# A change to a kernel

A Trainium2 kernel in Tile. Each change is traced through the code before it is run; then its result is given, and at the end why.

## The inputs

From the reference program:

~~~python
D_MODEL = 2048
BATCH = 1
SEQ = 512
DEPTH = 2
HEAD_DIM = 128
N_HEADS_A = D_MODEL // HEAD_DIM
N_KV_A = 4
ROT_DIM = HEAD_DIM // 4
IDX_HEADS = 16
IDX_DIM = 64
IDX_ROT = IDX_DIM // 4
TOPK_MAX = 256
N_HEADS_B = D_MODEL // HEAD_DIM
N_KV_B = 4
BLOCK_Q = 128
PLE_DIM = 256
ROPE_THETA = 500000.0
LN_EPS = 1e-5
N_A_LAYERS = DEPTH // 2
N_B_LAYERS = DEPTH - N_A_LAYERS
ALPHA = (2.0 * DEPTH) ** 0.25
BETA = (8.0 * DEPTH) ** -0.25
WIDTH_A = N_HEADS_A * HEAD_DIM
KVW_A = N_KV_A * HEAD_DIM
SPLITS_A = tuple(int(c) for c in np.cumsum([WIDTH_A, KVW_A, KVW_A, WIDTH_A, IDX_HEADS * IDX_DIM, IDX_DIM]))
COLS_A = WIDTH_A + 2 * KVW_A + WIDTH_A + IDX_HEADS * IDX_DIM + IDX_DIM + IDX_HEADS
WIDTH_B = N_HEADS_B * HEAD_DIM
KVW_B = N_KV_B * HEAD_DIM
kernel_name = "yoco_dsa_stickbreaking_deepnorm_ple"
_drawn_inputs = setup_inputs
def setup_inputs(seed: int = 0) -> dict:
    key = jax.random.key(seed)
    ks = jax.random.split(key, 12)
    nrm = jax.random.normal
    x = nrm(ks[0], (BATCH, SEQ, D_MODEL), jnp.float32)
    p = nrm(ks[1], (DEPTH, BATCH, SEQ, PLE_DIM), jnp.float32)
    positions = jnp.broadcast_to(jnp.arange(SEQ, dtype=jnp.int32)[None, :], (BATCH, SEQ))
    w_in_a = nrm(ks[2], (N_A_LAYERS, D_MODEL, COLS_A), jnp.float32) * D_MODEL ** -0.5
    w_o_a = nrm(ks[3], (N_A_LAYERS, WIDTH_A, D_MODEL), jnp.float32) * (WIDTH_A ** -0.5 * BETA)
    w_kv_b = nrm(ks[4], (D_MODEL, 2 * KVW_B), jnp.float32) * D_MODEL ** -0.5
    w_in_b = nrm(ks[5], (N_B_LAYERS, D_MODEL, 2 * WIDTH_B), jnp.float32) * D_MODEL ** -0.5
    w_o_b = nrm(ks[6], (N_B_LAYERS, WIDTH_B, D_MODEL), jnp.float32) * (WIDTH_B ** -0.5 * BETA)
    ln_g = 1.0 + 0.02 * nrm(ks[7], (DEPTH, D_MODEL), jnp.float32)
    ln_b = 0.02 * nrm(ks[8], (DEPTH, D_MODEL), jnp.float32)
    w_ple = nrm(ks[9], (DEPTH, PLE_DIM, D_MODEL), jnp.float32) * PLE_DIM ** -0.5
    w_ple_gate = nrm(ks[10], (DEPTH, D_MODEL, D_MODEL), jnp.float32) * D_MODEL ** -0.5
    return {"x": x, "p": p, "positions": positions, "w_in_a": w_in_a, "w_o_a": w_o_a,
            "w_kv_b": w_kv_b, "w_in_b": w_in_b, "w_o_b": w_o_b, "ln_g": ln_g, "ln_b": ln_b,
            "w_ple": w_ple, "w_ple_gate": w_ple_gate}
def setup_inputs(seed=0):
    import zlib
    import numpy as np
    out = dict(_drawn_inputs(seed))
    spreads = {}
    factors = {}
    for name, (base, spread) in spreads.items():
        noise = np.random.default_rng([zlib.crc32(name.encode()), seed]).standard_normal(out[name].shape)
        drawn = base * np.exp(spread * noise) if base else spread * noise
        out[name] = __import__('jax').numpy.asarray(drawn.astype(out[name].dtype))
    for name, factor in factors.items():
        out[name] = (out[name] * factor).astype(out[name].dtype)
    return out
~~~

## The kernel

This version passes the check below. Parts that the changes do not touch are left out, as marked.

~~~python
import math
from collections import deque
from contextlib import ExitStack
import concourse.bass as bass
import concourse.tile as tile
from concourse import mybir
from concourse._compat import with_exitstack
from concourse.masks import make_identity
F32 = mybir.dt.float32
F32R = mybir.dt.float32r
I32 = mybir.dt.int32
AF = mybir.ActivationFunctionType
# ... lines 13 to 15 left out
T = 512
H = T // 2
D = 2048
NK = D // 128
NSEL = 128
ALPHA = 4.0 ** 0.25
# ... lines 22 to 37 left out
def run(gen):
    for _ in gen:
        pass
def steps(gen, n):
    for _ in range(n):
        next(gen, None)
# ... lines 44 to 75 left out
):
    nc = tc.nc
    pe = nc.tensor
    pinned = [False]
# ... lines 80 to 94 left out
    top = ctx.enter_context(tc.tile_pool(name="top", bufs=1))
    dram = ctx.enter_context(tc.tile_pool(name="dram", bufs=1, space=DRAM))
    psum = ctx.enter_context(tc.tile_pool(name="psum", bufs=1, space=PSUM))
    ctx.enter_context(tc.manual_schedule(engines={nc.tensor.engine}))
    def bank(i, name="ps"):
        return psum.tile([128, 512], F32, name=name, tag=f"bank{i}")
    def split(hi, lo, src, eng=dve):
        act.activation(hi, src, AF.Copy)
        eng.tensor_tensor(lo, src, hi.bitcast(F32), ALU.subtract)
# ... lines 104 to 113 left out
    XH = [top.tile([128, T], F32R, name=f"xh{k}") for k in range(NK)]
    XL = [top.tile([128, T], F32R, name=f"xl{k}") for k in range(NK)]
    F = [top.tile([128, 4, T], F32, name=f"f{c}") for c in range(4)]
    def fblock(n):
        return F[n // 4][:, n % 4]
    dve.memset(fblock(0), 0.0)
    dve.tensor_copy(XL[15], fblock(0))
    spun = bank(7, "spun")
    for _ in range(6):
        pe.matmul(spun, XL[15][:, :128], XL[15], start=True, stop=True)
    def plain(kb):
        return XH[kb], XL[kb]
    units = []
    def add_job(src, c0, n=512, nk=NK, strassen=False):
        if n <= 128:
            units.extend((src.rearrange("(k p) n -> p k n", p=128)[:, k : k + 8, c0 : c0 + n],) for k in (0, 8))
# ... lines 130 to 156 stand in the diff
                continue
            if len(unit) == 1:
                _, k, n = unit[0].shape
            else:
                k, n = 2, unit[-1]
            raw = raw.rearrange("p a n -> p (a n)")[:, : k * n].rearrange("p (k n) -> p k n", k=k)
            if len(unit) == 1:
                nc.sync.dma_start(raw, unit[0])
            else:
                src, a, b, c0, n = unit
                rows = src.rearrange("(k p) n -> p k n", p=128)
                step = b - a
                if sent[0] < 2:
                    halves.extend((raw[:, i], rows[:, a + i * step, c0 : c0 + n]) for i in range(2))
                    if len(halves) == 4:
                        for n in (0, 2, 1, 3):
                            nc.sync.dma_start(*halves[n])
                else:
                    nc.sync.dma_start(raw, rows[:, a : b + 1 : step, c0 : c0 + n])
            raws.append(raw)
            sent[0] += 1
        return raws.popleft()
    class Ahead:
        def __init__(self, items, n):
            self.items, self.n, self.waiting = items, n, deque()
        def prime(self):
            while len(self.waiting) < self.n:
                it = next(self.items, None)
                if it is None:
                    break
                self.waiting.append(it)
            return self
        def __next__(self):
            self.prime()
            it = next(self.items, None)
            if it is not None:
# ... lines 193 to 199 stand in the diff
                for k in range(0, nk, 4):
                    if k % 8 == 0:
                        raw = next_raw()
                    parts = weight_parts()
                    four = [w[:, : 4 * n].rearrange("p (k n) -> p k n", k=4) for w in parts]
                    split(*four, raw[:, k % 8 : k % 8 + 4])
                    yield from zip(*([w[:, a] for a in range(4)] for w in four))
                continue
            for _ in range(nk // 2):
                raw = next_raw()
                for a in range(2):
                    wh, wl = weight_parts()
                    split(wh[:, :n], wl[:, :n], raw[:, a])
                    yield wh, wl
    def first_items():
        for k2 in range(NK // 2):
# ... lines 216 to 219 left out
            for c in range(2):
                raw = next_raw()
                for a in range(2):
                    wh, wl = weight_parts()
# ... lines 224 to 232 left out
    def plain_stream(*jobs):
        return Ahead(plain_items(jobs), 2)
    def gemm_w(items, get, banks, n=512, order=range(NK)):
        for i, kb in enumerate(order):
            wh, wl = next(items)
            x = get(kb)
            for j, out in enumerate(banks):
                a, b = j * 128, min(n, (j + 1) * 128)
                mm3(out[: b - a], (wh[:, a:b], wl[:, a:b]), x, i == 0, i == len(order) - 1)
                yield
    PAIRED = [(c, k) for k in range(4) for c in (0, 1)] + [(c, k) for c in (0, 1) for k in range(4, 8)]
    def gemm_two(items, get, two):
        for c, k2 in PAIRED:
            for kb in (2 * k2, 2 * k2 + 1):
                wh, wl = next(items)
# ... lines 248 to 251 left out
    def gemm_x(items, get, banks):
        for kb in range(NK):
            w = next(items)
            xh, xl = get(kb)
            for t, out in enumerate(banks):
                s = slice(t * 128, (t + 1) * 128)
                mm3(out, (xh[:, s], xl[:, s]), w, kb == 0, kb == NK - 1)
                yield
    bg = deque()
    def paced(fn, *args):
        was, pinned[0] = pinned[0], True
        fn(*args)
        pinned[0] = was
    def one():
        paced(bg.popleft())
    def pumped(gen, every=1):
        for i, _ in enumerate(gen):
            if bg and i % every == 0:
                one()
            yield
# ... lines 272 to 285 stand in the diff
                cols = slice(j * 128, (j + 1) * 128)
                q = tuple(w.rearrange("p (b c) -> p b c", b=5) for w in weight_parts(640))
                t = tuple(wp.tile([128, 2, 128], F32R, name=n, tag=n, bufs=3) for n in ("sh", "sl"))
                split(*q, raw[:, :, cols])
                split(*t, st[:, :, cols])
                if j and u:
                    ready = prepare()
# ... lines 293 to 302 stand in the diff
            b11, t1 = ((XH[k][:, s], XL[k][:, s]) for s in (slice(0, H), slice(H, T)))
            b21, b22 = ((XH[k + 8][:, s], XL[k + 8][:, s]) for s in (slice(0, H), slice(H, T)))
            t2, t3, t4 = ((C3[k][0][:, i], C3[k][1][:, i]) for i in range(3))
            for j in range(rows):
                pinned[0] = k == j == 0
                a11, a22, a12, s1, s2, s3, s4 = next(items)
                pinned[0] = False
                terms = ((a11, b11), (a12, b21), (s2, t2), (s3, t3), (s1, t1), (s4, b22), (a22, t4))
                for i, (a, b) in enumerate(terms):
                    first, final = (j == 0, j == 1) if rows == 2 else (i % 2 == 0, i % 2 == 1 or i == 6)
                    mm3(M[i][:, j], a, b, k == 0 and first, k == NK // 2 - 1 and final)
                    yield
    def quarter(x, i, j0=0, rows=2):
# ... lines 316 to 324 stand in the diff
        act.activation(c21, m7, AF.Copy)
        act.activation(c12, m5, AF.Copy)
        dve.tensor_tensor(c11, m2, u, ALU.add)
        dve.tensor_tensor(u, m6, u, ALU.subtract)
        pinned[0] = False
        def onto(c, a, b, op):
            dve.tensor_tensor(c, a, b, op)
        def rest():
            dve.tensor_tensor(c22, c12, c21, ALU.subtract)
            dve.tensor_tensor(c12, m3, c12, ALU.subtract)
            dve.tensor_tensor(c21, m4, c21, ALU.add)
        paced(rest)
        last = ((c12, c12, u, ALU.subtract), (c21, u, c21, ALU.subtract), (c22, c22, u, ALU.add))
        return [lambda ops=ops: onto(*ops) for ops in last]
    def combine_last(wp, M, dst):
        m1, m2, m6, m7, m5, m3, m4 = M
        u = wp.tile([128, 2, H], F32, name="u", tag="u", bufs=1)
        c11, c22, c12, c21 = (dst(i) for i in range(4))
        pinned[0] = True
        act.activation(u, m1, AF.Copy)
        for out, a, b, op in (
            (c11, m2, u, ALU.add),
            (u, m6, u, ALU.subtract),
            (c21, u, m7, ALU.subtract),
# ... lines 349 to 354 stand in the diff
        pinned[0] = False
    def build_plain(k):
        for n in (k, k + 8):
            split(*plain(n), fblock(n))
    def stream_sums(k, tf, t1, C3):
        x0, x1 = fblock(k), fblock(k + 8)
        b21, b22 = x1[:, 0:H], x1[:, H:T]
        def sums():
            dve.tensor_tensor(t1, x0[:, H:T], x0[:, 0:H], ALU.subtract)
            dve.tensor_tensor(tf[:, 1], b22, x0[:, H:T], ALU.subtract)
            dve.tensor_tensor(tf[:, 0], b22, t1, ALU.subtract)
            dve.tensor_tensor(tf[:, 2], tf[:, 0], b21, ALU.subtract)
        return [sums, lambda: split(*C3[k], tf)]
    def turn_first(k, t1):
        split(XH[k][:, H:T], XL[k][:, H:T], t1)
    def first_chunk(gemm, TF, T1, C3, stream):
        for k in range(8):
            if k < 7:
                if k > 0:
                    paced(build_plain, k + 1)
            else:
                items = stream().prime()
            steps(gemm, 4)
            if k < 4:
                for piece in stream_sums(k + 4, TF[k % 2], T1[k + 4], C3):
                    paced(piece)
                    steps(gemm, 2)
            else:
                steps(gemm, 4)
            if k:
                paced(turn_first, k - 1, T1[k - 1])
        run(gemm)
        turn_first(7, T1[7])
        return items
    def c3_tiles(wp, ks):
        return [tuple(wp.tile([128, 3, H], F32R, name=f"c3{s}{k}") for s in "hl") for k in ks]
    PAIRS = [n for k in range(8) for n in (k, k + 8)]
    for k in range(8):
        units.append((xT, 2 * k, 2 * k + 1, 0, T))
        units.extend((w_in_a, 2 * k, 2 * k + 1, c, 512) for c in (C_IQ, C_K))
    add_job(w_in_a, C_IK, 80)
    add_job(w_in_a, C_IQ + 512)
    add_job(w_in_a, C_V)
    for g in range(4):
        add_job(w_in_a, C_Q + g * 512)
    for g in range(4):
        add_job(w_in_a, C_G + g * 512)
    PARTS = [512, 512, 512, 256, 256]
    LAST_PARTS = [512, 512, 512, 256, 128, 128]
    def add_parts(src, parts, first=0):
        for i, n in enumerate(parts):
# ... lines 406 to 419 stand in the diff
    x2 = dram.tile([D, T], F32, name="x2")
    for k in (4, 5, 6, None, 7, None, 0, 1, 2, 3):
        if k is None:
            first = 4 * (units[-1][1] == 14)
            units.append((x2.rearrange("(k p) t -> p k t", p=128)[:, first : first + 4, H:T],))
        else:
            units.append((w_in_b, 2 * k, 2 * k + 1, D, 512))
    for g in range(1, 4):
        add_job(w_in_b, D + g * 512)
    add_finish(1, w_o_b)
    def rope_tables(wk, Ct, St, inv, sgn, posf):
        ang = wk.tile([128, T], F32, name="ang", tag="ang", bufs=2)
        kk = wk.tile([128, T], F32, name="kk", tag="kk", bufs=2)
        magic = 12582912.0
# ... lines 434 to 453 left out
    def spare(name, first=4):
# ... lines 455 to 466 left out
    def all_items():
        yield from first_items()
        yield from plain_items([(80, NK), *[(512, NK)] * 10])
    items = Ahead(all_items(), 2)
# ... lines 471 to 485 left out
    late = slice(NSEL, T)
# ... lines 487 to 529 left out
    banks = late_banks((4, 5, 6, 7))
    kbanks = mm_banks("k")
    gemm = first_pair((banks, kbanks))
    steps(gemm, 32)
    gemm = pumped(gemm, 2)
# ... lines 535 to 540 left out
    ps = bank(4, "ik")
    run(pumped(gemm_w(items, plain, [ps], 80)))
    drain()
# ... lines 544 to 555 left out
    banks = late_banks(range(4))
    gemm = gemm_w(items, late_plain, banks)
    steps(gemm, 24)
    pt = bank(5, "iwt")
# ... lines 560 to 586 left out
    banks = [bank(b, "v") for b in (4, 5, 6, 7)]
    interleave(index_scores(), 48, pumped(gemm_x(items, plain, banks)), 40, lead=22)
    drain()
# ... lines 590 to 592 left out
    K = [tuple(pkv.tile([128, T], F32R, name=f"k{s}{g}") for s in "hl") for g in range(4)]
    V = [tuple(pkv.tile([128, 512], F32R, name=f"v{s}{t}") for s in "hl") for t in range(4)]
    def split_queries(g):
        Q = []
        for h in range(4):
            q = tuple(pkv.tile([128, T], F32R, name=f"q{s}", tag=f"q{s}", bufs=4) for s in "hl")
# ... lines 599 to 609 left out
        bg.append(lambda g=g: rope(KF[g]))
        bg.append(lambda g=g: split(*K[g], KF[g]))
    def topk(i):
# ... lines 613 to 615 left out
        def first():
            dve.max(m8, am[i])
            dve.match_replace(wk, m8, am[i], GONE)
        def more():
# ... lines 620 to 626 left out
        bg.append(lambda i=i: bg.extendleft(reversed(topk(i))))
# ... lines 628 to 630 left out
        banks = [bank(b + 4 * (g % 2), "q") for b in range(4)]
# ... lines 632 to 636 left out
    drain()
    Q = split_queries(0)
# ... lines 639 to 643 left out
    def attend(g, Q):
        d = slice(g * 128, (g + 1) * 128)
        P = {}
        def scores(i):
# ... lines 648 to 651 left out
            for h in range(4):
                ps = spare("s")
                mm3(ps[:, :w], [q[:, s] for q in Q[h]], [k[:, :w] for k in K[g]], True, True)
                p = P[i][:, h, :w]
                mx, nm, rs, ri = (sm[:, h, j : j + 1] for j in range(4))
# ... lines 657 to 662 left out
        def apply(i):
            po = bank(7, "o")
            ready = []
            def values(kb, parts):
                mm3(po, [v[:, d] for v in V[kb]], parts, kb == 0, kb == i)
            for kb in range(i + 1):
                pt = spare("pt")
                for h in range(4):
                    pe.transpose(pt[:, h * 128 : (h + 1) * 128], P[i][:, h, kb * 128 : (kb + 1) * 128], ident)
                parts = tuple(pb.tile([128, 512], F32R, name=f"p{x}", tag=f"p{x}", bufs=2) for x in "hl")
                split(*parts, pt)
                yield
                if ready:
                    values(*ready.pop())
# ... lines 677 to 683 stand in the diff
            yield from merge(*([scores(i + 1)] if i < 3 else []), apply(i))
    for g in range(4):
        banks = mm_banks("g")
        interleave(attend(g, Q), 36, gemm_w(items, plain, banks), 50 - 6 * (g == 0), lead=8 + 6 * (g == 0))
        if g < 3:
            Q = split_queries(g + 1)
        for h in range(4):
            sg = pb.tile([128, T], F32, name="sg", tag="sg", bufs=2)
            act.activation(sg, banks[h], AF.Silu)
            dve.tensor_tensor(F[g][:, h], F[g][:, h], sg, ALU.mult)
    pb_.close()
    pkv_.close()
    pa_.close()
# ... lines 697 to 716 stand in the diff
            h, l = parts
            ps = bank(b, "sum")
            pe.matmul(ps, neg, h, start=True, stop=False)
            steps(between, 1)
            pe.matmul(ps, neg, l, start=False, stop=True)
            return ps
        def square(n):
# ... lines 724 to 807 stand in the diff
        q_parts = parts_of(Qs)
        def embed(c, where):
            banks = [bank(b, "pe") for b in where]
# ... lines 811 to 834 stand in the diff
        gitems = plain_stream(*[(n, NK) for n in parts]).prime()
        def normalise(n):
            y = fblock(n)
            if n:
                centre_block(n)
            dve.tensor_tensor(y, y, rs, ALU.mult)
            affine = dict(bias=lnc[:, 1, layer, n : n + 1], scale=lnc[:, 0, layer, n : n + 1])
            hi, lo = plain(n)
            act.activation(hi, y, AF.Identity, **affine)
            act.activation(y, y, AF.Identity, **affine)
            dve.tensor_tensor(lo, y, hi.bitcast(F32), ALU.subtract)
        normalise(0)
        run(fourth)
        two = [[bank(b, f"g{c}") for b in where] for c, where in enumerate(((6, 7, 0, 1), (2, 3, 4, 5)))]
        gemm = gemm_two(gitems, plain, two)
        for k in range(1, NK):
# ... lines 851 to 856 stand in the diff
        with tc.tile_pool(name=f"pe{layer}", bufs=1, side="right") as ep:
            def gated(n, b, t=slice(0, T)):
                sg = ep.tile([128, T], F32, name="sg", tag="sg", bufs=4)[:, t]
                act.activation(sg, b[:, t], AF.Sigmoid)
                dve.tensor_tensor(sg, sg, E[n][:, t], ALU.mult)
                dve.tensor_tensor(fblock(n)[:, t], fblock(n)[:, t], sg, ALU.add)
            def store(n, k, t=slice(0, T)):
                rows = last[n * 128 : (n + k) * 128, t].rearrange("(j p) t -> p j t", p=128)
                nc.sync.dma_start(rows, F[n // 4][:, n % 4 : n % 4 + k, t])
            def close(n, b):
                for t in (slice(0, H), slice(H, T)):
                    gated(n, b, t)
                    store(n, 1, t)
            first = 0
# ... lines 871 to 874 left out
            for c, (n, where) in enumerate(plan):
# ... lines 876 to 897 left out
                drain()
            drain()
# ... lines 900 to 902 left out
    TF, T1, C3 = [], [], []
    shared = []
    def first_sums(E8):
        shared.extend(E8)
        C3.extend(c3_tiles(ps_.enter_context(tc.tile_pool(name="sp0", bufs=1)), range(4)))
        flat, first = (e.rearrange("p n t -> p (n t)") for e in E8)
# ... lines 909 to 915 left out
        kitems.prime()
    pk_, pv_ = ExitStack(), ExitStack()
    finish_layer(0, xT, x2, (pk_, pv_), first_sums, first_blocks)
    def restore(raw, k):
        split(XH[k][:, H:T], XL[k][:, H:T], raw[:, k % 4])
    def gate_items():
        for k, n in ((0, 6), (4, 2)):
            yield from plain_items([(512, n)])
            raw = next_raw()
            bg.extend(lambda raw=raw, k=k: restore(raw, k) for k in range(k, k + 4))
        yield from plain_items([(512, 8), *[(512, NK)] * 3])
    with ps_:
        sp = ps_.enter_context(tc.tile_pool(name="sp1", bufs=1))
        C3.extend(c3_tiles(sp, range(4, 8)))
# ... lines 930 to 936 stand in the diff
            s = slice(t * 128, (t + 1) * 128)
            ps = bank(2, "vt")
            for g in range(4):
                pe.transpose(ps[:, g * 128 : (g + 1) * 128], Vf[:, g, s], ident)
            act.activation(Vf[:, :, s], ps.rearrange("p (g d) -> p g d", g=4), AF.Copy)
        for n, dst in enumerate((Vf, *F)):
            M = product_banks(4 - n)
            gemm = pumped(gemm_s(items, C3, M), 8)
            if n == 1:
                steps(gemm, 40)
                for t in range(4):
                    steps(gemm, 16)
                    turn_values(t)
            run(gemm)
            drain()
            if n == 4:
                items = Ahead(gate_items(), 2).prime()
# ... lines 954 to 957 left out
    pc = pc_.enter_context(tc.tile_pool(name="pc", bufs=1))
    K, Q = {}, {}
    V = [tuple(pc.tile([128, 4, 128], F32R, name=f"v{s}{t}") for s in "hl") for t in range(4)]
    def split_keys(g):
        K[g] = tuple(pc.tile([128, T], F32R, name=f"k{s}", tag=f"k{s}", bufs=2) for s in "hl")
# ... lines 963 to 965 left out
    def split_scaled(g, i):
        qh, ql = (pc.tile([128, 4, 128], F32R, name=f"q{s}", tag=f"q{s}", bufs=4) for s in "hl")
        src = F[g][:, :, i * 128 : (i + 1) * 128]
        act.activation(qh, src, AF.Copy, scale=HSCALE)
        dve.scalar_tensor_tensor(ql, src, HSCALE, qh.bitcast(F32), ALU.mult, ALU.subtract)
        Q[i] = tuple(a.rearrange("p h q -> p (h q)") for a in (qh, ql))
    def gate_first(banks):
        for kb in (*range(8, NK), *range(8)):
            wh, wl = next(items)
# ... lines 975 to 982 left out
    def work():
# ... lines 984 to 987 left out
    def sticks(g, Q):
        units = [(i, kb) for i in range(4) for kb in range(i, -1, -1)]
# ... lines 990 to 993 left out
        def logits(u):
            i, kb = units[u]
            z = spare("z")
            ks = slice(kb * 128, (kb + 1) * 128)
            mm3(z, [k[:, ks] for k in K[g]], Q[i], True, True)
            e = work()
            keep = kb == i > 1
            sp = px.tile([128, 512], F32, name="run", tag="run", bufs=2) if keep else work()
# ... lines 1002 to 1007 left out
            parts = tuple(px.tile([128, 512], F32R, name=f"s{s}", tag=f"s{s}", bufs=4) for s in "hl")
# ... lines 1009 to 1015 left out
                below = tuple(px.tile([128, 512], F32R, name=f"r{s}", tag=f"s{s}", bufs=4) for s in "hl")
# ... lines 1017 to 1020 left out
        def weights(u):
            i, kb = units[u]
            z, parts = state[u]
            terms = [(neg, p) for p in (later[u] if kb < i else ())] + [(tri, p) for p in parts]
            for n, (m, p) in enumerate(terms, 1):
                pe.matmul(z, m, p, start=False, stop=n == len(terms), skip_group_check=True)
            a = work()
            act.activation(a, z, AF.Exp)
            if kb == i:
                strict(a)
            parts = tuple(pa_late[0].tile([128, 512], F32R, name=f"a{s}", tag=f"a{s}", bufs=2) for s in "hl")
            split(*parts, a)
            state[u] = parts
        def values(u):
            i, kb = units[u]
            if kb == i:
# ... lines 1037 to 1043 stand in the diff
            for fn, u in ((logits, s), (weights, s - 1), (values, s - 2)):
                if 0 <= u < 10:
                    fn(u)
                    yield
                if g and s == 1 and fn == logits:
                    for _ in range(4):
                        yield
    log_exp()
    bg.append(lambda: split_keys(0))
    for i in range(2):
        bg.append(lambda i=i: split_scaled(0, i))
    banks = mm_banks("g")
    gemm = pumped(gate_first(banks))
    steps(gemm, 9)
    first = sticks(0, Q)
    steps(first, 1)
    for i in range(4):
        bg.append(lambda i=i: split_values(i))
# ... lines 1062 to 1066 left out
    drain()
    pv_.close()
    pa_late = [px_.enter_context(ss(name="pal", bufs=1, side="right"))]
    for g in range(4):
# ... lines 1071 to 1080 left out
        drain()
# ... lines 1082 to 1092 left out
def kernel(x, p, positions, w_in_a, w_o_a, w_kv_b, w_in_b, w_o_b, ln_g, ln_b, w_ple, w_ple_gate):
# ... lines 1094 to 1109 left out
    ln = np.stack([np.asarray(ln_g), np.asarray(ln_b)]).reshape(2, 2, NK, 128)
# ... lines 1111 to 1125 left out
    args = [
        nc.dram_tensor(n, a.shape, mybir.dt.from_np(a.dtype), kind="ExternalInput").ap() for n, a in ins.items()
    ]
    args.append(nc.dram_tensor("out_0_dram", (D, T), F32, kind="ExternalOutput").ap())
# ... lines 1130 to 1133 left out
~~~

## The check

Each version is built for the chip and then run in the instruction-level simulator with its race detector on. The run must end, and the outputs must be finite and agree with the reference within bounds. A version can fail by a data race, a semaphore race, a deadlock, NaN or inf, wrong values, a read of memory that it has not written, or a refusal by the build. The simulator fills memory that was never written with NaN and refuses most reads of bytes that still belong to an earlier tile. Tile gives a tile its slot at its first write; tiles of one tag take their slots in the order in which the code first writes them, while other ready work may be reordered; a deadlock over slots is found when the kernel is built.

## Change 1, to the kernel above

~~~diff
--- before.py
+++ after.py
@@ -130,27 +130,35 @@
             return
         step = nk // 2
         for k in range(step):
-            if strassen:
-                units.append((src, k, c0))
-            else:
-                units.append((src, 2 * k, 2 * k + 1, c0, n))
+            a, b = (k, k + step) if strassen else (2 * k, 2 * k + 1)
+            units.append((src, a, b, c0, n))
     raws = deque()
     halves = []
     sent = [0]
-    def load_sums(raw, src, k, c0):
+    spread = [0]
+    spare_raws = [None]
+    def add_sums(src, c0, n):
+        units.extend((src, k, c0, n) for k in range(0, NK // 2, 512 // n))
+    def load_sums(raw, src, k, c0, n):
+        h, ks = n // 2, 512 // n
         rows = src.rearrange("(k p) n -> p k n", p=128)
-        left, right = slice(c0, c0 + 256), slice(c0 + 256, c0 + 512)
-        nc.sync.dma_start(raw[:, 0:2], rows[:, k : k + 1, left].broadcast_to([128, 2, 256]))
-        both = raw[:, 3:5].rearrange("p a n -> p (a n)")
-        nc.sync.dma_start(both, rows[:, k + 8, c0 : c0 + 512])
-        nc.sync.dma_start(raw[:, 2], rows[:, k, right])
-        pool.dma_start(raw[:, 0], rows[:, k, right], accum_op=ALU.add)
-        pool.dma_start(raw[:, 1], rows[:, k + 8, left], accum_op=ALU.add)
+        left, right = slice(c0, c0 + h), slice(c0 + h, c0 + n)
+        near, far = slice(k, k + ks), slice(k + 8, k + 8 + ks)
+        a21, a11, a22, a12 = (rows[:, r, c] for r in (near, far) for c in (left, right))
+        slots = [raw[:, i].rearrange("p (k n) -> p k n", k=ks) for i in range(5)]
+        for i, block in ((0, a21), (1, a21), (3, a22), (4, a12), (2, a11)):
+            nc.sync.dma_start(slots[i], block)
+        pool.dma_start(slots[0], a11, accum_op=ALU.add)
+        pool.dma_start(slots[1], a22, accum_op=ALU.add)
     def next_raw():
-        while sent[0] < len(units) and len(raws) < 4:
-            raw = top.tile([128, 5, 256], F32, name="raw", tag="raw", bufs=4)
+        while sent[0] < len(units) and len(raws) < (5 if len(units[sent[0]]) == 4 else 3):
             unit = units[sent[0]]
-            if len(unit) == 3:
+            if len(unit) == 4 and spread[0] % 5 > 2:
+                raw = spare_raws[0].tile([128, 5, 256], F32, name="more", tag="more", bufs=2)
+            else:
+                raw = top.tile([128, 5, 256], F32, name="raw", tag="raw", bufs=3)
+            if len(unit) == 4:
+                spread[0] += 1
                 load_sums(raw, *unit)
                 raws.append(raw)
                 sent[0] += 1
@@ -193,7 +201,7 @@
                 self.waiting.append(it)
             return self.waiting.popleft()
     def weight_parts(n=512):
-        return tuple(top.tile([128, n], F32R, name=n_, tag=n_, bufs=3) for n_ in ("wh", "wl"))
+        return tuple(top.tile([128, 640], F32R, name=w, tag=w, bufs=3)[:, :n] for w in ("wh", "wl"))
     def plain_items(jobs):
         for n, nk in jobs:
             if n <= 128:
@@ -272,14 +280,37 @@
     def drain():
         while bg:
             one()
-    def strassen_items(widths, wp):
+    def strassen_items(n, wp):
+        def prepare():
+            raw = next_raw().rearrange("p a n -> p (a n)")
+            q = raw.rearrange("p (b n) -> p b n", b=4)
+            st = wp.tile([128, 4, 256], F32, name="st", tag="st", bufs=2)
+            dve.tensor_tensor(st[:, 0], q[:, 0], q[:, 2], ALU.add)
+            dve.tensor_tensor(st[:, 2], q[:, 1], q[:, 0], ALU.add)
+            return q, st
+        ready = prepare()
+        for u in range(n * NK // 2 - 1, -1, -1):
+            q, st = ready
+            dve.tensor_tensor(st[:, 1], st[:, 0], q[:, 1], ALU.add)
+            dve.tensor_tensor(st[:, 3], q[:, 3], st[:, 1], ALU.add)
+            for j in range(2):
+                wh, wl = weight_parts(384)
+                sh = wp.tile([128, 4, 128], F32R, name="sh", tag="sh", bufs=3)
+                sl = wp.tile([128, 4, 128], F32R, name="sl", tag="sl", bufs=3)
+                qh, ql = (w.rearrange("p (b c) -> p b c", b=3) for w in (wh, wl))
+                split(qh, ql, q[:, 1:4, j * 128 : (j + 1) * 128])
+                split(sh, sl, st[:, :, j * 128 : (j + 1) * 128])
+                if j and u:
+                    ready = prepare()
+                yield [(qh[:, i], ql[:, i]) for i in range(3)] + [(sh[:, i], sl[:, i]) for i in range(4)]
+    def summed_items(n_units, wp):
         def prepare():
             raw = next_raw()
             st = wp.tile([128, 2, 256], F32, name="st", tag="st", bufs=2)
             dve.tensor_tensor(st[:, 0], raw[:, 1], raw[:, 2], ALU.add)
             return raw, st
         ready = prepare()
-        for u in range(len(widths) * NK // 2 - 1, -1, -1):
+        for u in range(n_units - 1, -1, -1):
             raw, st = ready
             dve.tensor_tensor(st[:, 1], raw[:, 4], st[:, 0], ALU.add)
             for j in range(2):
@@ -293,10 +324,11 @@
                 s3, s1, a11, a22, a12 = ((q[0][:, i], q[1][:, i]) for i in range(5))
                 s2, s4 = ((t[0][:, i], t[1][:, i]) for i in range(2))
                 yield a11, a22, a12, s1, s2, s3, s4
-    def strassen_stream(widths, wp):
-        return Ahead(strassen_items(widths, wp), 2)
     def product_banks(first):
         return [bank((first + i) % 8, f"m{i}").rearrange("p (j t) -> p j t", j=2) for i in range(7)]
+    def half_banks(where):
+        halves = [bank(b, f"h{i}")[:, n * H : (n + 1) * H] for i, b in enumerate(where) for n in range(2)]
+        return [m.rearrange("p (j t) -> p j t", j=1) for m in halves[:7]]
     def gemm_s(items, C3, M):
         rows = M[0].shape[1]
         for k in range(NK // 2):
@@ -316,9 +348,9 @@
         j = j0 + rows * (i % 2 == 0)
         t = H * (i in (1, 2))
         return x[:, j : j + rows, t : t + H]
-    def combine(wp, M, dst):
+    def combine(wp, M, dst, tag="u"):
         m1, m2, m6, m7, m5, m3, m4 = M
-        u = wp.tile([128, 2, H], F32, name="u", tag="u", bufs=1)[:, : m1.shape[1]]
+        u = wp.tile([128, 2, H], F32, name="u", tag=tag, bufs=1)[:, : m1.shape[1]]
         c11, c22, c12, c21 = (dst(i) for i in range(4))
         pinned[0] = True
         act.activation(u, m1, AF.Copy)
@@ -349,6 +381,27 @@
             (c22, m5, c21, ALU.add),
             (c12, m5, u, ALU.add),
             (c12, m3, c12, ALU.subtract),
+            (c21, c21, m4, ALU.subtract),
+        ):
+            dve.tensor_tensor(out, a, b, op)
+        pinned[0] = False
+    def combine_onto(wp, M, dst):
+        m1, m2, m6, m7, m5, m3, m4 = M
+        u, v = (wp.tile([128, 2, H], F32, name=n, tag=t, bufs=1)[:, :1] for n, t in (("uo", "th"), ("vo", "tl")))
+        c11, c22, c12, c21 = (dst(i) for i in range(4))
+        pinned[0] = True
+        act.activation(u, m1, AF.Copy)
+        for out, a, b, op in (
+            (c11, c11, m2, ALU.add),
+            (c11, c11, u, ALU.add),
+            (u, m6, u, ALU.subtract),
+            (v, u, m7, ALU.subtract),
+            (c22, c22, v, ALU.add),
+            (c21, c21, v, ALU.add),
+            (c22, c22, m5, ALU.add),
+            (c12, c12, u, ALU.subtract),
+            (c12, c12, m5, ALU.subtract),
+            (c12, c12, m3, ALU.add),
             (c21, c21, m4, ALU.subtract),
         ):
             dve.tensor_tensor(out, a, b, op)
@@ -406,14 +459,16 @@
             if i >= first:
                 add_job(src, sum(parts[:i]), n)
     def add_finish(layer, w_o):
-        add_parts(w_o, PARTS)
+        units.extend((w_o, k, k + 8, 0, 512) for k in range(8))
+        for c0, n in ((512, 512), (1024, 512), (1536, 256), (1792, 256)):
+            add_sums(w_o, c0, n)
         add_job(pT[layer], 0, nk=2)
         for c in range(4):
             add_job(w_ple[layer], c * 512, nk=2)
         units.extend((w_ple_gate[layer], 2 * k, 2 * k + 1, c * 512, 512) for c, k in PAIRED)
         add_parts(w_ple_gate[layer], LAST_PARTS if layer else PARTS, 2)
     add_finish(0, w_o_a)
-    units.extend((w_kv_b, k, k + 8, 0, 512) for k in range(8))
+    add_job(w_kv_b, 0, strassen=True)
     add_job(w_kv_b, 512, strassen=True)
     for g in range(4):
         add_job(w_in_b, g * 512, strassen=True)
@@ -677,7 +732,7 @@
                     yield
                 ready.append((kb, parts))
             values(*ready.pop())
-            act.activation(F[g][:, :, i * 128 : (i + 1) * 128], po.rearrange("p (h q) -> p h q", h=4), AF.Copy)
+            act.activation(F[g][:, :, i * 128 : (i + 1) * 128], po.rearrange("p (h q) -> p h q", h=4), AF.Copy, scale=1.0 / ALPHA)
             yield
         yield from scores(0)
         for i in range(4):
@@ -697,20 +752,18 @@
     def finish_layer(layer, resid, last, keep, early, ahead):
         def chunk_rows(src, c):
             return src[c * 512 : (c + 1) * 512, :].rearrange("(j p) t -> p j t", p=128)
-        E8 = [
-            kept.enter_context(tc.tile_pool(name=f"e{i}{layer}", bufs=1, side="right")).tile([128, 4, T], F32, name=f"E{i}")
-            for i, kept in enumerate(keep)
-        ]
-        fp_ = ExitStack()
-        fp = fp_.enter_context(tc.tile_pool(name=f"fp{layer}", bufs=1, side="right"))
-        E = [E8[n // 4][:, n % 4] for n in range(8)] + [fp.tile([128, T], F32, name=f"e{n}") for n in range(8, NK)]
-        S = fp.tile([128, T], F32, name="S")
-        rs = fp.tile([128, T], F32, name="rs")
         lp_ = ExitStack()
-        lp = lp_.enter_context(tc.tile_pool(name=f"ln{layer}", bufs=1, side="right"))
-        Qs, cen = (lp.tile([128, T], F32, name=n) for n in ("Qs", "cen"))
+        lp = lp_.enter_context(tc.tile_pool(name=f"ln{layer}", bufs=1))
+        S, Qs, cen, rs = (lp.tile([128, T], F32, name=n) for n in ("S", "Qs", "cen", "rs"))
+        tp_ = ExitStack()
+        tp = tp_.enter_context(tc.tile_pool(name=f"tp{layer}", bufs=1))
+        wp_ = ExitStack()
+        wp = wp_.enter_context(tc.tile_pool(name=f"wp{layer}", bufs=1, side="right"))
+        C3 = c3_tiles(wp, range(8))
+        spare_raws[0] = wp
+        work = [lp, 1]
         def parts_of(src):
-            parts = tuple(lp.tile([128, T], F32R, name=n, tag=n, bufs=2) for n in ("th", "tl"))
+            parts = tuple(work[0].tile([128, T], F32R, name=n, tag=n, bufs=work[1]) for n in ("th", "tl"))
             split(*parts, src)
             return parts
         def total(parts, b, between):
@@ -724,84 +777,119 @@
             if n == 0:
                 act.activation(Qs, fblock(n), AF.Square)
                 return
-            sq = lp.tile([128, T], F32, name="sq", tag="sq", bufs=2)
+            sq = work[0].tile([128, T], F32, name="sq", tag="sq", bufs=work[1])
             act.activation(sq, fblock(n), AF.Square)
             dve.tensor_tensor(Qs, Qs, sq, ALU.add)
-        def moments(n):
-            dve.tensor_tensor(S, S, fblock(n), ALU.add)
-            square(n)
-        def centre(n):
-            dve.tensor_tensor(fblock(n), fblock(n), cen, ALU.subtract)
-            square(n)
         def centre_block(n):
             dve.tensor_tensor(fblock(n), fblock(n), dm, ALU.subtract)
-        def centred_residual(n):
-            y = fblock(n)
-            dve.scalar_tensor_tensor(y, y, ALPHA, cen, ALU.mult, ALU.subtract)
-        def onto(n, b):
-            dve.tensor_tensor(fblock(n), fblock(n), b, ALU.add)
-        wo = plain_stream(*[(512, NK)] * 3, *[(256, NK)] * 2).prime()
-        split(*plain(0), fblock(0))
+        def centre(c, j):
+            two = F[c][:, j : j + 2]
+            dve.tensor_tensor(two, two, cen[:, None].broadcast_to([128, 2, T]), ALU.subtract)
+        def sum_block(n):
+            if n == 1:
+                dve.tensor_tensor(S, fblock(0), fblock(1), ALU.add)
+            else:
+                dve.tensor_tensor(S, S, fblock(n), ALU.add)
+        def add_residual(c, j):
+            pool.dma_start(F[c][:, j : j + 2], chunk_rows(resid, c)[:, j : j + 2], accum_op=ALU.add)
+        def moments(c, js):
+            pieces = []
+            for j in js:
+                if j % 2 == 0:
+                    pieces.append(lambda j=j: centre(c, j))
+                if c:
+                    pieces.append(lambda n=4 * c + j: sum_block(n))
+                pieces.append(lambda n=4 * c + j: square(n))
+            return pieces
+        def all_items():
+            yield from plain_items([(512, NK)])
+            yield from summed_items(24, wp)
+        wo = Ahead(all_items(), 2).prime()
+        paced(build_plain, 0)
         banks = [bank(b, "o0") for b in (4, 5, 6, 7)]
-        gemm = gemm_w(wo, plain, banks)
-        for k in range(NK):
-            if k < NK - 1:
-                paced(split, *plain(k + 1), fblock(k + 1))
+        gemm = gemm_w(wo, plain, banks, order=PAIRS)
+        late = []
+        for k in range(8):
+            if k < 7:
+                paced(build_plain, k + 1)
             steps(gemm, 4)
-            if k % 4 == 3:
-                nc.sync.dma_start(F[k // 4], chunk_rows(resid, k // 4))
+            tf = tp.tile([128, 3, H], F32, name="tf", tag="tf", bufs=2)
+            t1 = tp.tile([128, H], F32, name="t1", tag="t1", bufs=2)
+            for piece in stream_sums(k, tf, t1, C3):
+                paced(piece)
+                steps(gemm, 2)
+            if late:
+                paced(*late.pop())
+            late.append((turn_first, k, t1))
         run(gemm)
+        paced(*late.pop())
+        tp_.close()
         tc.keep_in_program_order(act.preload_act_table_set("abs_reciprocal_sqrt_and_small"))
-        def first_onto(j, b):
-            y = F[0][:, j]
-            dve.scalar_tensor_tensor(y, y, ALPHA, b, ALU.mult, ALU.add)
-        def sum_first(j):
-            if j == 1:
-                dve.tensor_tensor(S, F[0][:, 0], F[0][:, 1], ALU.add)
-            elif j:
-                dve.tensor_tensor(S, S, F[0][:, j], ALU.add)
-        for j in range(4):
-            bg.append(lambda j=j, b=banks[j]: first_onto(j, b))
-            bg.append(lambda j=j: sum_first(j))
-        def gemm_part(stream, c, n, where, every):
-            banks = [bank(b, f"o{c}") for b in where]
-            return banks, pumped(gemm_w(stream, plain, banks, n), every)
-        for c, where in ((1, (0, 1, 2, 3)), (2, (4, 5, 6, 7))):
-            banks, gemm = gemm_part(wo, c, 512, where, 3)
-            if c == 1:
-                steps(gemm, 36)
-                ps = total(parts_of(S), 7, gemm)
-                act.activation(cen, ps, AF.Copy, scale=-1.0 / 512.0)
-                bg.extend(lambda n=n: centre(n) for n in range(4))
-            bg.extend(lambda n=n: centred_residual(n) for n in range(4 * c, 4 * c + 4))
-            run(gemm)
-            drain()
-            for j, b in enumerate(banks):
-                bg.append(lambda n=4 * c + j, b=b: onto(n, b))
-                bg.append(lambda n=4 * c + j: moments(n))
-        banks, gemm = gemm_part(wo, 3, 256, (0, 1), 2)
-        bg.extend(lambda n=n: centred_residual(n) for n in range(12, 16))
+        for j, b in enumerate(banks):
+            paced(lambda j=j, b=b: act.activation(F[0][:, j], b, AF.Copy))
+            if j % 2:
+                add_residual(0, j - 1)
+        M = product_banks(0)
+        gemm = gemm_s(wo, C3, M)
+        steps(gemm, 36)
+        gemm = pumped(gemm, 4)
+        bg.extend(lambda n=n: sum_block(n) for n in range(1, 4))
+        steps(gemm, 16)
+        drain()
+        ps = total(parts_of(S), 7, gemm)
+        paced(lambda: act.activation(cen, ps, AF.Copy, scale=-1.0 / 512.0))
+        bg.extend(moments(0, range(4)))
         run(gemm)
         drain()
-        for j, b in enumerate(banks):
-            bg.append(lambda n=12 + j, b=b: onto(n, b))
-            bg.append(lambda n=12 + j: moments(n))
-        banks, gemm = gemm_part(wo, 3, 256, (2, 3), 2)
-        steps(gemm, 28)
+        nc.sync.dma_start(F[3][:, 2:4], chunk_rows(resid, 3)[:, 2:4])
+        for c, first in ((1, 7), (2, None)):
+            bg.extend(combine(lp, M, lambda i: quarter(F[c], i), "th"))
+            bg.extend(lambda j=j, c=c: add_residual(c, j) for j in (0, 2))
+            if c == 1:
+                M = product_banks(first)
+                gemm = pumped(gemm_s(wo, C3, M), 4)
+                steps(gemm, 60)
+                bg.append(lambda: centre(3, 2))
+                bg.extend(moments(1, range(4)))
+                run(gemm)
+                drain()
+        M = half_banks((6, 7, 0, 1))
+        gemm = pumped(gemm_s(wo, C3, M), 3)
+        steps(gemm, 40)
+        bg.extend(moments(2, range(4)))
+        run(gemm)
+        drain()
+        pieces = combine(lp, M, lambda i: quarter(F[3], i, 0, 1), "th")
+        bg.extend(pieces)
+        bg.append(lambda: add_residual(3, 0))
+        tp = tp_.enter_context(tc.tile_pool(name=f"pt{layer}", bufs=1))
+        M = half_banks((2, 3, 4, 5))
+        gemm = pumped(gemm_s(wo, C3, M), 3)
+        steps(gemm, 32)
+        bg.extend(moments(3, range(2)))
         raw = next_raw()
         PT = []
         for a in range(2):
-            h, l = (lp.tile([128, T], F32R, name=f"pt{x}{a}") for x in "hl")
+            h, l = (tp.tile([128, T], F32R, name=f"pt{x}{a}") for x in "hl")
             split(h, l, raw[:, a])
             PT.append((h, l))
         pitems = plain_stream(*[(512, 2)] * 4).prime()
         run(gemm)
         drain()
         act.activation(cen, cen, AF.Copy, scale=0.25)
-        for j, b in enumerate(banks):
-            onto(14 + j, b)
+        combine_onto(lp, M, lambda i: quarter(F[3], i, 2, 1))
+        wp_.close()
+        E8 = [
+            kept.enter_context(tc.tile_pool(name=f"e{i}{layer}", bufs=1, side="right")).tile([128, 4, T], F32, name=f"E{i}")
+            for i, kept in enumerate(keep)
+        ]
+        fp_ = ExitStack()
+        fp = fp_.enter_context(tc.tile_pool(name=f"fp{layer}", bufs=1, side="right"))
+        E = [E8[n // 4][:, n % 4] for n in range(8)] + [fp.tile([128, T], F32, name=f"e{n}") for n in range(8, NK)]
+        ep_ = ExitStack()
+        work[:] = ep_.enter_context(tc.tile_pool(name=f"ep{layer}", bufs=1, side="right")), 2
         for j in range(2):
-            dve.tensor_tensor(S, S, fblock(14 + j), ALU.add)
+            sum_block(14 + j)
         s_parts = parts_of(S)
         for j in range(2):
             square(14 + j)
@@ -811,24 +899,24 @@
             yield from gemm_w(pitems, PT.__getitem__, banks, order=range(2))
             for j in range(4):
                 act.activation(E[4 * c + j], banks[j], AF.Copy)
-        run(embed(0, (4, 5, 6, 7)))
-        second = embed(1, (0, 1, 2, 3))
+        run(embed(0, (6, 7, 0, 1)))
+        second = embed(1, (2, 3, 4, 5))
         steps(second, 2)
-        yps = total(s_parts, 4, second)
+        yps = total(s_parts, 6, second)
         dm, va, sd = S, Qs, cen
         steps(second, 2)
-        qps = total(q_parts, 5, second)
+        qps = total(q_parts, 7, second)
         dve.scalar_tensor_tensor(dm, yps, -1.0 / D, cen, ALU.mult, ALU.subtract)
         dve.tensor_tensor(va, dm, dm, ALU.mult)
         dve.scalar_tensor_tensor(va, qps, -1.0 / D, va, ALU.mult, ALU.subtract)
-        dve.tensor_scalar(va, va, 1.0e-5, None, ALU.add)
+        dve.tensor_scalar(va, va, 1.0e-5 / ALPHA**2, None, ALU.add)
         act.activation(rs, va, AF.Abs_reciprocal_sqrt)
         run(second)
         centre_block(0)
         dve.tensor_tensor(sd, rs, rs, ALU.mult)
         dve.scalar_tensor_tensor(sd, sd, -0.5, va, ALU.mult, ALU.mult)
         dve.scalar_tensor_tensor(rs, sd, 1.5, rs, ALU.add, ALU.mult)
-        run(embed(2, (6, 7, 0, 1)))
+        run(embed(2, (0, 1, 6, 7)))
         fourth = embed(3, (2, 3, 4, 5))
         steps(fourth, 4)
         parts = LAST_PARTS if layer else PARTS
@@ -851,6 +939,8 @@
             paced(normalise, k)
             steps(gemm, 5 if k > 1 else 4)
         steps(gemm, 22)
+        ep_.close()
+        tp_.close()
         lp_.close()
         tc.keep_in_program_order(nc.scalar.preload_act_table_set("sigmoid_and_others"))
         early = early(E8)
@@ -930,7 +1020,7 @@
         Kf, Vf = shared
         banks = [bank(b, "k") for b in range(4)]
         gemm = gemm_w(kitems, plain, banks, order=PAIRS)
-        items = first_chunk(gemm, TF, T1, C3, lambda: strassen_stream([512] * 5, sp))
+        items = first_chunk(gemm, TF, T1, C3, lambda: Ahead(strassen_items(5, sp), 2))
         for g in range(4):
             act.activation(Kf[:, g], banks[g], AF.Copy)
         def turn_values(t):
@@ -1037,7 +1127,7 @@
                 out[i] = bank(7, "o")
             mm3(out[i], [v[:, g] for v in V[kb]], state.pop(u), kb == i, kb == 0)
             if kb == 0:
-                act.activation(F[g][:, :, i * 128 : (i + 1) * 128], out[i].rearrange("p (h q) -> p h q", h=4), AF.Copy)
+                act.activation(F[g][:, :, i * 128 : (i + 1) * 128], out[i].rearrange("p (h q) -> p h q", h=4), AF.Copy, scale=1.0 / ALPHA)
         for s in range(12):
             if s > 2 and units[s - 3][1] == 0 and g < 3:
                 bg.append(lambda i=units[s - 3][0]: split_scaled(g + 1, i))
~~~

### Trace

1. Hunks in order.
- `add_job`: Strassen jobs become 5-tuples `(src, k, k+8, c0, n)`.
- `add_sums`/`load_sums`/`next_raw`: 4-tuples. Tag "raw" drops from 4 to 3 slots, a new tag "more" has 2 slots in `spare_raws[0]`, and the limit is 5 or 3.
- `weight_parts`: tile [128, 640], sliced to n.
- `strassen_items`: DVE sums, 3+4 splits. `summed_items`: the old body, with a unit count.
- `half_banks`: new, seven [128, 1, 256] views over four PSUM banks.
- `combine` gains a tag. `combine_onto` is new, on tags "th" and "tl".
- `add_finish`: w_o as 8 pair units plus sum units.
- Both attention outputs get `scale=1.0 / ALPHA`.
- `finish_layer`: pools lp, tp, wp, ep; Winograd products for chunks 1 to 3; residual by accumulating DMA; eps / ALPHA**2.
- `first_chunk` caller: `Ahead(strassen_items(5, sp), 2)`.

2. Do unit counts and tuple lengths agree? w_o gives 8 five-tuples. `add_sums` gives `range(0, 8, 512 // n)`: 8, 8 (wait-free steps of 1 would need n=512), so this needs correcting in the next step.

3. Correction: the sum jobs are (512,512), (1024,512), (1536,256), (1792,256). Only the first two have n=512 in (c0, n), with step 1 and 8 units each; the last two step by 2 and give 4 each. The total is 24, matching `summed_items(24, wp)`. `strassen_items(5, sp)` runs 5*16//2 = 40 units against 5 jobs of 8. Lengths 1, 4 and 5 are separated by `if len(unit) == 4` and `if len(unit) == 1`.

4. Are the sums the right blocks? In `load_sums`, near-left is a21, near-right a11, far-left a22, far-right a12. Slots become a21+a11, a21+a22, a11, a22, a12, as in the removed version. In `strassen_items`, q0..q3 are a21, a11, a22, a12; st0 = a21+a22 = s1, st2 = a11+a21 = s3, st1 = s1+a11 = s2, st3 = a12+s2 = s4. The yield order a11, a22, a12, s1..s4 matches the unpacking in `gemm_s`. With n=256, h=128 and ks=2, each slot views as [128, 2, 128] and each DMA block is [128, 2, 128].

5. Do the raw slots run into a cycle? In steady state five consecutive sum units take three "raw" and two "more", and the earlier raw has its splits traced before `ready = prepare()`. At the change from pair units, two plain raws plus spreads 0, 1, 2 want "raw", five tiles over three slots. The late DMAs wait for readers of plain raws that were already loaded, and those readers need none of the waiting tiles. Is `spare_raws[0]` set in time? Eight pair units come first, with at most three ahead, so the first sum load falls after `spare_raws[0] = wp` in each layer. The accumulate DMAs follow the plain ones over the same bytes, an overlap that Tile's access tracking orders by semaphore.

6. Does the arithmetic of the norm hold? y is now x + o/ALPHA, so variance shrinks by ALPHA**2 and eps is `1.0e-5 / ALPHA**2`. S holds blocks 0 to 3 uncentred (512·cen) plus centred others, so the mean shift is S/D − cen/4; `act.activation(cen, cen, AF.Copy, scale=0.25)` still supplies that. Blocks 14 and 15 are loaded, centred by `centre(3, 2)`, then receive products in `combine_onto`, then enter S and Qs. The values agree.

7. Tag "th" with one slot: `parts_of(S)`, then u for c=1, u for c=2, u for the first half, then "uo". A `drain()` stands between each pair, so readers precede the next first write in the code.

8. First product banks: `product_banks(0)` takes banks 0 to 6; banks 4 to 6 wait for their ACT copies into F[0], which were traced earlier. `total(..., 7, ...)` uses bank 7, also copied out. For c=1, `product_banks(7)` takes 7, 0..5, each freed by the first `combine`. No cycle there.

9. `half_banks((6, 7, 0, 1))`: the text is `[bank(b, f"h{i}")[:, n * H : (n + 1) * H] for i, b in enumerate(where) for n in range(2)]`. How many tiles does this make? The call stands in the element expression, so it is evaluated for each (i, n): i=0, n=0 calls `bank(6, "h0")`; i=0, n=1 calls `bank(6, "h0")` again. Eight calls produce eight distinct tiles, two per tag. `bank` is `psum.tile([128, 512], F32, name=name, tag=f"bank{i}")`, and the pool has `bufs=1`: one slot per tag.

10. Run `gemm_s` on them. `rows = M[0].shape[1]` is 1. At k=0, j=0: term i=0 writes M[0], tile A of tag bank6, which takes the slot when the previous bank 6 tile is released. Term i=1 writes M[1], tile B of tag bank6. B's first write needs A released.

11. When is A released? After all its accessors: the i=0 matmuls at k=1 to 7, then `act.activation(u, m1, AF.Copy)` in `combine`. Those k=1 matmuls are on TensorE after B's write, and `tc.manual_schedule(engines={nc.tensor.engine})` keeps TensorE in written order. So B waits for A's release, and A's release waits for matmuls behind B's write. Could a schedule reorder past it? Only TensorE work is involved, and its order is fixed.

12. Could one shared tile have been meant? `first, final = ... (i % 2 == 0, i % 2 == 1 or i == 6)` starts only even terms, which fits two products in one bank: as the Trainium skill's PSUM page states, a first matmul clears the written bits of the whole 2 KiB bank on the quadrants it writes, and the next without it overwrites where the bit is still clear, as on the other product's columns. That design needs one tile per bank; the list builds two.

13. Remaining places. `half_banks((2, 3, 4, 5))` repeats the fault. Pool stacking: lp and tp nest on one side, wp closes before E8 opens on the right, ep closes before tp and lp. `embed` uses banks 6, 7, 0, 1 after their combines. The pool space total cannot be formed from printed lines.

14. Weighing: the arithmetic and the raw slots hold; the slot cycle on tag bank6 in layer 0's chunk 3 is certain on every schedule and should be found while the kernel is built, before any simulated access. The forecast is a deadlock over PSUM slots.

Verdict before the run: it deadlocks (chance of passing: 4 in 100).

### Result

The version deadlocked.

~~~text
DeadlockException: Deadlock detected!
Tile more_7341 (needed by I-7342, InstDMACopy from kernel.py::150) is waiting for a slot of tag 'more' (without tag= or offset=, a tile's tag is its name) of pool 'wp0' (bufs=2); all of that tag's slots are held by more_6956, more_7031.
Tile h0_7222 (needed by I-7242, InstMatmult from kernel.py::105) is waiting for a slot of tag 'bank6' of pool 'psum' (bufs=1); all of that tag's slots are held by h0_7221.
Tile wh_7262 (needed by I-7266, InstActivation from kernel.py::88) is waiting for a slot of tag 'wh' (without tag= or offset=, a tile's tag is its name) of pool 'top' (bufs=3); all of that tag's slots are held by wh_7141, wh_7173, wh_7230.
Tile raw_7270 (needed by I-7271, InstDMACopy from kernel.py::150) is waiting for a slot of tag 'raw' (without tag= or offset=, a tile's tag is its name) of pool 'top' (bufs=3); all of that tag's slots are held by raw_6886, raw_7105, raw_7181.
Tile sh_7264 (needed by I-7268, InstActivation from kernel.py::88) is waiting for a slot of tag 'sh' (without tag= or offset=, a tile's tag is its name) of pool 'wp0' (bufs=3); all of that tag's slots are held by sh_7143, sh_7175, sh_7232.
Tile st_7349 (needed by I-7350, InstTensorTensor from kernel.py::88) is waiting for a slot of tag 'st' (without tag= or offset=, a tile's tag is its name) of pool 'wp0' (bufs=2); all of that tag's slots are held by st_7189, st_7278.
If the tiles on a line above must be live at the same time, raise bufs= for their tag or give some of them another tag.
  line 1220, in kernel: with tile.TileContext(nc, schedule_with_timeline_sim=True) as tc:
~~~

## Trying a fix

Step 9 found this fault and steps 10 and 11 its cycle: `h0_7222` needs a slot of 'bank6' (`bufs=1`) that `h0_7221` holds. These are the two tiles from `bank(6, "h0")`. The waits on 'more', 'wh', 'raw', 'sh' and 'st' are weight work backed up behind it. One tile per bank must serve both halves, in both `half_banks` calls.

~~~diff
--- before.py
+++ after.py
@@ -328,5 +328,6 @@
         return [bank((first + i) % 8, f"m{i}").rearrange("p (j t) -> p j t", j=2) for i in range(7)]
     def half_banks(where):
-        halves = [bank(b, f"h{i}")[:, n * H : (n + 1) * H] for i, b in enumerate(where) for n in range(2)]
+        full = [bank(b, f"h{i}") for i, b in enumerate(where)]
+        halves = [ps[:, n * H : (n + 1) * H] for ps in full for n in range(2)]
         return [m.rearrange("p (j t) -> p j t", j=1) for m in halves[:7]]
     def gemm_s(items, C3, M):
~~~

Each bank tag now gets one tile per call, with two disjoint 256-column views, so the second product no longer waits for the first. The flags in `gemm_s` fit: an even product clears the bank at k=0, and its odd partner finds clear bits and overwrites. The queued weight tiles should then drain. What remains is a later slot cycle that this one hid, or a fault in an unprinted line such as `mm3`; neither shows in the printed code. Chance of passing: 82 in 100.

The patched version passed the check.

The pass confirms the slot cycle and shows that no later fault hid behind it for the check; the patched version was not run on a chip. The patch cures the fault: each bank has one tile, sliced twice, and the one edit mends both `half_banks` calls. It keeps the whole change. The run did not test the two calls apart.

## Why change 1 failed

One slot per tag, held until every accessor of its tile is done, decides the case; it comes from `bufs=1` in the code and from the message. TensorE's written order closes the cycle. Before the change, `product_banks` made one tile for each bank it used, and a tile held a whole product, so no two live tiles of one group shared a tag.

On a chip. The build stops while the instructions are being ordered, so no program exists and nothing reaches a chip.

The trace in hindsight. The forecast was right, by the right cause: steps 9 to 11 decided it. Step 2 is incomplete: its "8, 8" gives only the counts of the first two sum jobs; step 3 completes them to 8, 8, 4 and 4, total 24. Step 8 is false where it has bank 7 freed by the first `combine`: that `combine` reads banks 0 to 6, and bank 7's "sum" tile is freed after `act.activation(cen, ps, AF.Copy, scale=-1.0 / 512.0)`. Its finding of no cycle there stands. The pass of the patched version bears out step 12's reading of the flags and step 5's finding on the raw slots, and it settles step 13's open space total, as far as the build and simulator go.

To carry over. When a comprehension both allocates a tile and slices it, count how many times the allocating call runs against the slots of its tag, especially where an engine's order is fixed and the slices are used in turn.
